# A change to a kernel

A Trainium2 kernel in raw Bass. Each change is traced through the code before it is run; then its result is given, and at the end why.

## The inputs

From the reference program:

~~~python
D_MODEL = 1024
BATCH = 1
SEQ = 512
DEPTH = 2
N_MIXERS = 2
N_POOL_LAYERS = (DEPTH + 1) // 2
N_ATTN_LAYERS = DEPTH // 2
POOL_WINDOWS = (2, 4, 8, 16)
N_POOL_GROUPS = len(POOL_WINDOWS)
POOL_GC = D_MODEL // N_POOL_GROUPS
HEAD_DIM = 64
N_HEADS = D_MODEL // HEAD_DIM
N_KV_HEADS = 4
N_GROUPS = N_HEADS // N_KV_HEADS
WINDOW = 128
BLOCK = 128
QKV_DIM = (N_HEADS + 2 * N_KV_HEADS) * HEAD_DIM
D_FF = 2816
CONV_W = 3
RMS_EPS = 1e-6
DEPTH_2 = 1
N_MIXERS_2 = 4
D_FF_2 = 4 * D_MODEL
CONV_KERNEL = 31
SHORT_CONV = 3
FOX_HEADS = 16
FOX_HEAD_DIM = D_MODEL // FOX_HEADS
Q_BLOCK = 128
GLA_HEADS = 4
GLA_DK = D_MODEL // 2
GLA_DV = D_MODEL
GLA_DK_HEAD = GLA_DK // GLA_HEADS
GLA_DV_HEAD = GLA_DV // GLA_HEADS
GLA_GATE_RANK = 16
GLA_TAU = 16.0
GLA_CHUNK = 64
_drawn_inputs = setup_inputs
def setup_inputs(seed=0):
    out = dict(first_inputs(seed))
    for name, value in second_inputs(seed + 1).items():
        if name != "x":
            out[name + "_2"] = value
    return out
def setup_inputs(seed=0):
    import zlib
    import numpy as np
    out = dict(_drawn_inputs(seed))
    spreads = {}
    factors = {'attn_b_qkv': 3.691,
     'attn_sinks': 3.156,
     'ffn_conv_b': 3.04,
     'a_b_in_2': 4.511,
     'a_ln_b_2': 5.132,
     'a_b_out_2': 3.093}
    for name, (base, spread) in spreads.items():
        noise = np.random.default_rng([zlib.crc32(name.encode()), seed]).standard_normal(out[name].shape)
        drawn = base * np.exp(spread * noise) if base else spread * noise
        out[name] = jnp.asarray(drawn.astype(out[name].dtype))
    for name, factor in factors.items():
        out[name] = (out[name] * factor).astype(out[name].dtype)
    return out
~~~

## The kernel

This version passes the check below. Parts that the changes do not touch are left out, as marked.

~~~python
from contextlib import ExitStack
import numpy as np
import concourse.bass as bass
from concourse import mybir
F32 = mybir.dt.float32
F32R = mybir.dt.float32r
ALU = mybir.AluOpType
ACT = mybir.ActivationFunctionType
AX_X = mybir.AxisListType.X
P = 128
D = 1024
T = 512
C = D // P
NBLK = T // P
EPS = 1e-6
WINDOWS = (2, 4, 8, 16)
PAD = max(WINDOWS)
HEADS, KV, HD = 16, 4, 64
REP = HEADS // KV
FF_PAIRS = 2816 // P
# ... lines 21 to 27 stand in the diff
MASKED = -1.0e30
VEC_PARTS = [("pool_b", C), ("pool_scale", C), ("g_mix0", C), ("g_mix1", C), ("g_ffn0", C), ("g_ffn1", C),
# ... lines 30 to 32 left out
VEC = {}
_at = 0
for _name, _n in VEC_PARTS:
    VEC[_name] = _at
    _at += _n
VEC_COLS = _at
CST_DIST, CST_INV, CST_ID = 0, 2 * P, 2 * P + PAD
CST_COLS = CST_ID + P
# ... lines 41 to 44 left out
        self.end_chain = chain + (2 * units if name == "pool" else units)
# ... lines 46 to 70 left out
def row(t, c):
    if isinstance(c, int):
        return t[:, c, :]
    return t[:, bass.ds(c, 1), :].rearrange("p o n -> p (o n)")
# ... lines 75 to 87 left out
def build(nc, xT, vec_in, cst_in, w_in, out):
    ph, UNITS, CHAINS = plan(w_in)
    order = list(ph.values())
    with ExitStack() as ctx:
        def sb(name, shape, dt=F32, scope=ctx):
            return scope.enter_context(nc.sbuf_tensor(name, shape, dt))
# ... lines 94 to 99 stand in the diff
        whi = sb("whi", [P, SLOTS, KT * P], F32R)
        wlo = sb("wlo", [P, SLOTS, KT * P], F32R)
        vec = sb("vec", [P, VEC_COLS])
        cst = sb("cst", [P, CST_COLS])
# ... lines 104 to 110 stand in the diff
        sq = sb("sq", [P, 2, T])
        u = sb("u", [P, 4, 2 + T])
        tmp = sb("tmp", [P, 4, T])
        gate = sb("gate", [P, 2, T])
        prod = sb("prod", [P, 2, T])
        with ExitStack() as own:
# ... lines 117 to 131 stand in the diff
            yhi = sb("yhi", [P, C, T], F32R, own)
        with ExitStack() as own:
            hv = sb("hv", [P, C, T], F32, own)
# ... lines 135 to 146 stand in the diff
        x_in = [sem(f"x_in{q}") for q in range(4)]
# ... lines 148 to 152 left out
        chain_done = sem("chain_done")
        acc_free = sem("acc_free")
        setup = sem("setup")
        xh_ready = sem("xh_ready")
        xl_ready = sem("xl_ready")
        sq_ready = sem("sq_ready")
        ssum_ready = sem("ssum_ready")
        norm_done = sem("norm_done")
        rms_ready = sem("rms_ready")
        rinv_ready = sem("rinv_ready")
        slide = sem("slide")
        pooled = sem("pooled")
# ... lines 165 to 171 left out
        qkv_ready = sem("qkv_ready")
# ... lines 173 to 186 stand in the diff
        sig_ready = sem("sig_ready")
        hc_ready = sem("hc_ready")
# ... lines 189 to 192 left out
        conv_done = sem("conv_done")
# ... lines 194 to 200 stand in the diff
        ln_scaled = sem("ln_scaled")
# ... lines 202 to 205 left out
        ident = cst[:, CST_ID:CST_ID + P]
        def v(name, e=0):
            return col(vec, VEC[name] + e)
# ... lines 209 to 217 stand in the diff
        for name in ph:
# ... lines 219 to 231 left out
        def _(sp):
# ... lines 233 to 247 left out
            last = ph["mlp_down3"]
            for c in range(C):
                sp.wait_ge(acc_free, last.chain + c + 1)
                sp.dma_start(out[:, c, :], res[:, c, :]).then_inc(stored, 16)
            sp.wait_ge(stored, 16 * C)
# ... lines 253 to 263 stand in the diff
                    last = nc.gpsimd.tensor_scalar(dgl[:, c % 2, k * P:(k + 1) * P], ident,
                                                   cwl[:, e:e + 1], None, ALU.mult)
                last.then_inc(diag_ready, 1)
        @block.tensor
        def _(pe):
# ... lines 269 to 272 left out
            def chain(p, i, k, hi, lo, count_x=None):
# ... lines 274 to 276 left out
                for t in range(p.tiles):
# ... lines 278 to 280 left out
                    mm = three(acc[k][:], whi[:, k, w], wlo[:, k, w], hi[:, t, :], lo[:, t, :],
                               t == 0, t == p.tiles - 1)
                mm.then_inc(chain_done, 1)
# ... lines 284 to 303 stand in the diff
                pe.wait_ge(act_lo, acts_before + p.tiles)
                run(pe, lambda i: [chain(p, i, k, ahi[:, buf], alo[:, buf]) for k in range(SLOTS)],
                    C // SLOTS)
            def feed_forward(kind, parts):
# ... lines 308 to 310 left out
                        down(f"{kind}_down{q - 1}", (q - 1) % 2, act0[f"{kind}_up{q - 1}"])
# ... lines 312 to 317 stand in the diff
                    c = 2 * g + o
                    if c >= 4:
                        pe.wait_ge(acc_free, c - 3)
                    for t in range(2):
                        pe.wait_ge(xl_ready, 2 * g + t + 1)
                        w = slice((2 * o + t) * P, (2 * o + t + 1) * P)
# ... lines 324 to 331 stand in the diff
            pe.wait_ge(cst_loaded, 16)
            for pr in range(2):
                for n in range(NBLK):
                    mm = nc.tensor.transpose(bank[6 + pr][:, n * P:(n + 1) * P],
                                             qkvT[:, 10 + pr, n * P:(n + 1) * P], ident)
                mm.then_inc(vT_done, 1)
            STEPS = [(n, g) for n in range(NBLK) for g in range(KV)]
            def keys(n):
                return P if n == 0 else 0
            def scores(s):
                n, g = STEPS[s]
                k0, half = keys(n), slice(HD * (g % 2), HD * (g % 2) + HD)
                if s >= 2:
                    pe.wait_ge(biased, REP * (s - 1))
                for i in range(REP):
                    o = (i % 2) * 2 * P
                    mm = nc.tensor.matmul(acc[2 * (s % 2) + i // 2][:, o + k0:o + 2 * P],
                                          qkvT[half, 4 * (g // 2) + i, n * P:(n + 1) * P],
                                          qkvT[half, 8 + g // 2, (n - 1) * P + k0:(n + 1) * P],
                                          start=True, stop=True)
# ... lines 352 to 386 stand in the diff
            feed_forward("ffn1", FF_PARTS)
            p = ph["ain"]
            def convolve(c):
                b = c % 2
                pe.wait_ge(hcl_ready, c + 1)
# ... lines 392 to 401 stand in the diff
                    pe.wait_ge(rms_ready, RR["ain"] + 2)
                pe.wait_ge(hv_ready, c + 1)
                mm = nc.tensor.matmul(norm[0][:], ones[:], hv[:, c, :], start=(c == 0), stop=(c == C - 1))
                if c == C - 1:
                    mm.then_inc(mean_done, 1)
# ... lines 407 to 436 left out
        def _(act):
# ... lines 438 to 446 left out
            def prepare(name, c, buf, reads_done):
                if name == "ain":
                    gain = col(gfm, c)
                else:
                    gain = v(GAIN[name], c)
                if reads_done:
                    act.wait_ge(chain_done, reads_done)
                nc.scalar.activation(row(xh, c), row(res, c), ACT.Copy, scale=gain).then_inc(xh_ready, 1)
                if name == "ain":
                    nc.scalar.activation(sq[:, 0, :], row(res, c), ACT.Square).then_inc(sq_ready, 1)
                    nc.scalar.activation(sq[:, 1, :], row(res, c), ACT.Square, scale=v("g_final", c))\
# ... lines 458 to 465 stand in the diff
                p = ph[name]
                def step(i):
                    for k in range(SLOTS):
                        split_hi(p.unit, i, k + AHEAD)
                        act.wait_ge(acc_free, p.chain + SLOTS * i + k + 1)
                        prepare(norm_name, SLOTS * i + k, k % 2, reads_done)
                run(act, step, C // SLOTS)
# ... lines 473 to 476 left out
            def ffn_up(name, layer, buf, first, buffer_free):
                p = ph[name]
                pair_base, act_base, q0 = pair0[name], act0[name], pair0[name] % FF_PAIRS
                def step(i):
                    for b in range(2):
                        pair = pair_base + 2 * i + b
                        for j in range(2):
# ... lines 484 to 490 stand in the diff
                            nc.scalar.activation(tmp[:, k, :], u[:, k, 2:2 + T], ACT.Identity,
                                                 scale=col(vec, par + 2), bias=col(vec, par + 3))\
# ... lines 493 to 501 left out
            def mlp_up(name, buf, first, buffer_free):
                p, act_base = ph[name], act0[name]
                def step(i):
# ... lines 505 to 511 stand in the diff
                            .then_inc(act_hi, 1)
                run(act, step, p.units // SLOTS, peel_first=bool(first))
# ... lines 514 to 528 left out
            act.dma_start(vec[:], vec_in).then_inc(vec_loaded, 16)
# ... lines 530 to 550 stand in the diff
            def qkv_step(i):
# ... lines 552 to 558 stand in the diff
                    nc.scalar.activation(row(qkvT, m), tmp[:, k, :], ACT.Identity, bias=v("b_qkv", m))\
                        .then_inc(qkv_ready, 1)
            run(act, qkv_step, 3, peel_first=True)
            for pr in range(2):
                act.wait_ge(vT_done, pr + 1)
# ... lines 564 to 578 stand in the diff
                if s >= 2:
                    act.wait_ge(pv_done, s - 1)
                for b in range(b0, 2):
# ... lines 582 to 601 stand in the diff
                .then_inc(taps_split, 1)
            p = ph["ain"]
            for c in range(C):
# ... lines 605 to 623 stand in the diff
                    act.wait_ge(sqsum_done, c - 1)
                nc.scalar.activation(sq[:, c % 2, :], hv[:, c, :], ACT.Square).then_inc(xcsq_ready, 1)
            act.wait_ge(sqsum_done, C)
            nc.scalar.activation(rms[:], norm[1][:], ACT.Sqrt, scale=1.0 / D, bias=eps[:]).then_inc(rms_ready, 1)
            for c in range(C):
                act.wait_ge(ln_scaled, c + 1)
                nc.scalar.activation(hv[:, c, :], hv[:, c, :], ACT.Silu, scale=v("ln_g", c), bias=v("ln_b", c))\
                    .then_inc(ln_silu, 1)
                act.wait_ge(ln_silu, c + 1)
                nc.scalar.activation(yhi[:, c, :], hv[:, c, :], ACT.Copy).then_inc(ln_hi, 1)
# ... lines 634 to 636 left out
        def _(dve):
            V = nc.vector
            def split_lo(base, i, k, tiles=KT):
                if isinstance(i, int) and base + SLOTS * i + k >= UNITS:
                    return
                s = k % SLOTS
                dve.wait_ge(hi_done, base + SLOTS * i + k + 1)
                V.tensor_tensor(wlo[:, s, 0:tiles * P], raw[:, s, 0:tiles * P],
                                whi[:, s, 0:tiles * P].bitcast(F32), ALU.subtract).then_inc(lo_done, 1)
            def prepare(name, c, buf, reads=True):
                gain = col(gfm, c) if name == "ain" else v(GAIN[name], c)
# ... lines 648 to 653 stand in the diff
                    dve.wait_ge(sq_ready, SQ[name] + per * c + which + 1)
                    dve.wait_ge(ssum_ready, SS[name] + per * c + which + 1)
                    V.tensor_tensor(ssum[:, which, :], ssum[:, which, :], sq[:, src, :], ALU.add)\
                        .then_inc(ssum_ready, 1)
# ... lines 658 to 678 stand in the diff
                        prepare(norm_name, c, k % 2)
                run(dve, step, C // SLOTS)
# ... lines 681 to 735 left out
            def feed_forward(kind, parts, layer, next_norm, rinv_count):
# ... lines 737 to 746 left out
                else:
# ... lines 748 to 762 stand in the diff
                    split_lo(0, 0, c // 2, 4)
# ... lines 764 to 766 left out
            def stepped(ins):
                nonlocal steps
# ... lines 769 to 797 stand in the diff
                for k in range(SLOTS):
# ... lines 799 to 801 left out
                    dve.wait_ge(chain_done, p.chain + SLOTS * i + k + 1)
                    if not isinstance(i, int):
                        dve.wait_ge(qkv_ready, SLOTS * i + k - 3)
# ... lines 805 to 863 stand in the diff
                    split_lo(p.unit, 0, 2 * c + j + AHEAD)
                    if c == 0 and j == 0:
                        dve.wait_ge(rms_ready, RR["ain"] + 1)
                        V.reciprocal(r1[:], rms[:]).then_inc(rinv_ready, 1)
                        dve.wait_ge(norm_done, ND["ain"] + 2)
                        dve.wait_ge(rinv_ready, 5)
                        V.tensor_tensor(mu[:], norm[1][:], r1[:], ALU.mult).then_inc(rinv_ready, 1)
# ... lines 871 to 879 stand in the diff
                        V.tensor_tensor(rinv[:], rinv[:], r1[:], ALU.mult).then_inc(rinv_ready, 1)
                        dve.wait_ge(rinv_ready, 9)
                    k = 2 * b + j
# ... lines 883 to 909 stand in the diff
            for c in range(C):
                V.tensor_tensor(hv[:, c, :], hv[:, c, :], rinv[:], ALU.mult).then_inc(ln_scaled, 1)
                if c >= 2:
                    dve.wait_ge(ln_hi, c - 1)
                    V.tensor_tensor(ylo[:, c - 2, :], hv[:, c - 2, :], yhi[:, c - 2, :].bitcast(F32),
                                    ALU.subtract).then_inc(ln_lo, 1)
            for c in (C - 2, C - 1):
# ... lines 917 to 923 stand in the diff
    return np.ascontiguousarray(w.reshape(k // P, P, n // P, P).transpose(2, 1, 0, 3).reshape(n // P, P, k))
def _cols(v_):
    return v_.reshape(-1, P).T
def kernel(**inputs):
# ... lines 928 to 935 left out
        at = 0
# ... lines 937 to 940 left out
    heads = [8 * pr + REP * half + i for pr in range(2) for i in range(REP) for half in range(2)]
    nq = HEADS * HD
    def by_head(t):
        return t.reshape(t.shape[:-1] + (HEADS, HD))[..., heads, :].reshape(t.shape)
# ... lines 945 to 951 stand in the diff
    for q, n in enumerate(MLP_PARTS):
# ... lines 953 to 967 left out
    vec = np.ascontiguousarray(np.concatenate([parts[name] for name, _ in VEC_PARTS], axis=1))
    dist = np.arange(P)[:, None] + P - np.arange(2 * P)[None, :]
    near = np.where((dist >= 0) & (dist < P), -dist, MASKED).astype(np.float32)
    inv = np.broadcast_to((1.0 / np.arange(1, PAD + 1)).astype(np.float32), (P, PAD))
    cst = np.ascontiguousarray(np.concatenate([near, inv, np.eye(P, dtype=np.float32)], axis=1))
# ... lines 973 to 981 left out
~~~

## The check

Each version is built for the chip and then run in the instruction-level simulator with its race detector on. The run must end, and the outputs must be finite and agree with the reference within bounds. A version can fail by a data race, a semaphore race, a deadlock, NaN or inf, wrong values, a read of memory that it has not written, or a refusal by the build. The simulator fills memory that was never written with NaN and refuses most reads of bytes that still belong to an earlier tile. The race detector takes semaphore waits and drains, with what follows from them, as order. Queue order serves between TensorE's matmuls and transposes, except in the row-tile case below; on another engine it does not order a compute instruction's write after an earlier compute instruction's read, whatever the distance. It also counts as data races, when nothing orders them, two engines on one PSUM bank and 32-partition quadrant, reads included; two matmuls from different row tiles of one tiling mode into one bank and quadrant; and two Pool instructions in which different Q7 cores both read or both write the same 16 partitions, the cores being counted from each operand's start partition. A wait on an engine's compute instruction covers its earlier compute instructions. Most reads of SBUF or PSUM bytes last written under another tensor's name are refused, padding included.

## Change 1, to the kernel above

~~~diff
--- before.py
+++ after.py
@@ -21,7 +21,7 @@
 FF_PARTS = (8, 8, 6)
 MLP_PARTS = (8, 8, 8, 8)
 TAPS = 31
-PE_TAPS = 11
+PE_TAPS = (14,) * 7 + (18,)
 SLOTS = 4
 AHEAD = 3
 KT = 8
@@ -94,6 +94,8 @@
         def sem(name):
             return ctx.enter_context(nc.semaphore(name))
         res = sb("res", [P, C, T])
+        with ExitStack() as own:
+            bias = sb("bias", [P, HEADS, 2 * P], F32, own)
         xh = sb("xh", [P, C, T], F32R)
         xl = sb("xl", [P, C, T], F32R)
         raw = sb("raw", [P, SLOTS, KT * P])
@@ -104,7 +106,7 @@
         ones = sb("ones", [P, P])
         eps = sb("eps", [P, 1])
         gfm = sb("gfm", [P, C])
-        sink8 = sb("sink8", [P, HEADS])
+        r1 = sb("r1", [P, T])
         rms = sb("rms", [P, T])
         rinv = sb("rinv", [P, T])
         ssum = sb("ssum", [P, 2, T])
@@ -117,15 +119,16 @@
             ahi = sb("ahi", [P, 2, 8, T], F32R, own)
             alo = sb("alo", [P, 2, 8, T], F32R, own)
         with ExitStack() as own:
-            zp = sb("zp", [P, 3, PAD + T], F32, own)
+            zp = sb("zp", [P, 3, 2, PAD + T], F32, own)
         with ExitStack() as own:
             ohi = sb("ohi", [P, C, T], F32R, own)
         with ExitStack() as own:
             qkvT = sb("qkvT", [P, 12, T], F32, own)
             olo = sb("olo", [P, C, T], F32R, own)
             vt = sb("vt", [P, NBLK, 2, P], F32, own)
-            prob = sb("prob", [P, 2, REP, 2 * P], F32, own)
+            prob = sb("prob", [P, 3, REP, 2 * P], F32, own)
             pT = sb("pT", [P, 2, 2, REP * P], F32, own)
+            oq = sb("oq", [P, 2, REP * HD], F32, own)
             stat = sb("stat", [P, 6, NBLK * KV, REP], F32, own)
         with ExitStack() as own:
             ylo = sb("ylo", [P, C, T], F32R, own)
@@ -135,12 +138,11 @@
             hc = sb("hc", [P, 2, TAPS - 1 + T], F32, own)
             hch = sb("hch", [P, 2, TAPS - 1 + T], F32R, own)
             hcl = sb("hcl", [P, 2, TAPS - 1 + T], F32R, own)
-            dgh = sb("dgh", [P, 2, PE_TAPS * P], F32R, own)
-            dgl = sb("dgl", [P, 2, PE_TAPS * P], F32R, own)
+            dgh = sb("dgh", [P, 2, max(PE_TAPS) * P], F32R, own)
+            dgl = sb("dgl", [P, 2, max(PE_TAPS) * P], F32R, own)
             cwh = sb("cwh", [P, C * TAPS], F32R, own)
             cwl = sb("cwl", [P, C * TAPS], F32, own)
             mu = sb("mu", [P, T], F32, own)
-            r1 = sb("r1", [P, T], F32, own)
         bank = [ctx.enter_context(nc.psum_tensor(f"bank{b}", [P, T], F32)) for b in range(8)]
         acc = bank[0:4]
         norm = bank[4:6]
@@ -173,14 +175,16 @@
         vT_done = sem("vT_done")
         v_ready = sem("v_ready")
         scores_done = sem("scores_done")
+        bias_ready = sem("bias_ready")
         biased = sem("biased")
         max_steps = sem("max_steps")
         exp_done = sem("exp_done")
         den_steps = sem("den_steps")
-        prob_ready = sem("prob_ready")
         pT_done = sem("pT_done")
         pT_ready = sem("pT_ready")
         pv_done = sem("pv_done")
+        o_scaled = sem("o_scaled")
+        oT_done = sem("oT_done")
         o_hi = sem("o_hi")
         o_lo = sem("o_lo")
         x2_ready = sem("x2_ready")
@@ -194,7 +198,6 @@
         tap_steps = sem("tap_steps")
         hv_ready = sem("hv_ready")
         mean_done = sem("mean_done")
-        mu_ready = sem("mu_ready")
         xc_ready = sem("xc_ready")
         xcsq_ready = sem("xcsq_ready")
         sqsum_done = sem("sqsum_done")
@@ -209,9 +212,9 @@
         NORMS = ["pool", "ffn0", "qkv", "ffn1", "ain", "mlp"]
         GAIN = {"pool": "g_mix0", "ffn0": "g_ffn0", "qkv": "g_mix1", "ffn1": "g_ffn1", "mlp": "g_mlp2"}
         X = {name: C * k for k, name in enumerate(NORMS)}
-        SS = {"pool": 0, "ffn0": 9, "qkv": 18, "ffn1": 27, "ain": 36, "mlp": 36 + 17}
+        SS = {"qkv": 0, "ffn1": 9, "ain": 18, "mlp": 18 + 17}
         SQ = {"pool": 0, "ffn0": 8, "qkv": 16, "ffn1": 24, "ain": 32, "mlp": 48}
-        ND = {"pool": 0, "ffn0": 1, "qkv": 2, "ffn1": 3, "ain": 4, "mlp": 6}
+        ND = {"qkv": 0, "ffn1": 1, "ain": 2, "mlp": 4}
         RR = {"pool": 0, "ffn0": 1, "qkv": 2, "ffn1": 3, "ain": 4, "mlp": 7}
         pair0, act0 = {}, {}
         pairs = acts = 0
@@ -253,11 +256,16 @@
         @block.gpsimd
         def _(pool):
             pool.wait_ge(cst_loaded, 16)
+            pool.wait_ge(chain_done, ph["qkv"].end_chain)
+            for h in range(HEADS):
+                slope = float(np.float32(2.0 ** (-8.0 / HEADS * (h + 1))))
+                nc.gpsimd.tensor_scalar(bias[:, h, :], cst[:, CST_DIST:CST_DIST + 2 * P], slope * HD ** 0.5,
+                                        None, ALU.mult).then_inc(bias_ready, 1)
             pool.wait_ge(taps_split, 2)
             for c in range(C):
                 if c >= 2:
                     pool.wait_ge(conv_done, c - 1)
-                for k in range(PE_TAPS):
+                for k in range(PE_TAPS[c]):
                     e = c * TAPS + k
                     nc.gpsimd.tensor_scalar(dgh[:, c % 2, k * P:(k + 1) * P], ident,
                                             cwh[:, e:e + 1].bitcast(F32), None, ALU.mult)
@@ -284,20 +292,23 @@
             def sum_features(name, which=0):
                 adds = 17 if name == "ain" else 9
                 pe.wait_ge(ssum_ready, SS[name] + adds)
-                if which == 0 and name != "pool":
+                if which == 0:
                     pe.wait_ge(rms_ready, RR[name])
                 nc.tensor.matmul(norm[which][:], ones[:], ssum[:, which, :], start=True, stop=True)\
                     .then_inc(norm_done, 1)
+            def sum_squares(count):
+                for c in range(C):
+                    pe.wait_ge(sq_ready, count + c + 1)
+                    mm = nc.tensor.matmul(norm[0][:], ones[:], sq[:, c % 2, :], start=(c == 0), stop=(c == C - 1))
+                    mm.then_inc(sqsum_done, 1)
             def project(name, first):
                 p = ph[name]
                 def step(i):
                     peeled = first is not None and isinstance(i, int) and i == 0
                     for k in range(SLOTS):
                         chain(p, i, k, xh, xl, X[first] if peeled and k == 0 else None)
-                        if peeled and k == 0:
+                        if peeled and k == 0 and first != "ffn0":
                             sum_features(first)
-                            if first == "ain":
-                                sum_features(first, 1)
                 run(pe, step, p.units // SLOTS, peel_first=first is not None)
             def down(name, buf, acts_before):
                 p = ph[name]
@@ -312,6 +323,7 @@
                 q = len(parts) - 1
                 down(f"{kind}_down{q}", q % 2, act0[f"{kind}_up{q}"])
             pe.wait_ge(setup, 1)
+            sum_squares(SQ["pool"])
             for g in range(4):
                 pe.wait_ge(lo_done, g + 1)
                 for o in range(2):
@@ -324,8 +336,8 @@
                         mm = three(acc[c % 4][:], whi[:, g, w], wlo[:, g, w], xh[:, 2 * g + t, :],
                                    xl[:, 2 * g + t, :], t == 0, t == 1)
                     mm.then_inc(chain_done, 1)
-                if g == 1:
-                    sum_features("pool")
+            pe.wait_ge(rms_ready, 1)
+            sum_squares(SQ["ffn0"])
             feed_forward("ffn0", FF_PARTS)
             project("qkv", "qkv")
             pe.wait_ge(qkv_ready, 12)
@@ -352,35 +364,50 @@
                 mm.then_inc(scores_done, 1)
             def transposes(s):
                 n, _ = STEPS[s]
-                pe.wait_ge(prob_ready, REP * (s + 1))
+                pe.wait_ge(exp_done, s + 1)
                 if s >= 1:
                     pe.wait_ge(pT_ready, s)
                 for b in range(keys(n) // P, 2):
                     for i in range(REP):
                         mm = nc.tensor.transpose(bank[4 + b][:, i * P:(i + 1) * P],
-                                                 prob[:, s % 2, i, b * P:(b + 1) * P], ident)
+                                                 prob[:, s % 3, i, b * P:(b + 1) * P], ident)
                 mm.then_inc(pT_done, 1)
             def values(s):
                 n, g = STEPS[s]
                 pe.wait_ge(pT_ready, s + 1)
                 if s == 0:
                     pe.wait_ge(v_ready, 2)
-                if s >= 4 and g % 2 == 0:
-                    pe.wait_ge(o_lo, s // 2 - 1)
+                else:
+                    pe.wait_ge(o_scaled, s)
                 half = slice(HD * (g % 2), HD * (g % 2) + HD)
-                for b in range(keys(n) // P, 2):
-                    mm = nc.tensor.matmul(bank[6 + (s // 2) % 2][half, :], vt[:, n - 1 + b, g // 2, half],
-                                          pT[:, s % 2, b, :], start=(b == keys(n) // P), stop=(b == 1))
+                b0 = keys(n) // P
+                for i in range(REP):
+                    for b in range(b0, 2):
+                        mm = nc.tensor.matmul(bank[6][:, i * HD:(i + 1) * HD], pT[:, s % 2, b, i * P:(i + 1) * P],
+                                              vt[:, n - 1 + b, g // 2, half], start=(b == b0), stop=(b == 1))
                 mm.then_inc(pv_done, 1)
+            def out_transposes(s):
+                pe.wait_ge(o_scaled, s + 1)
+                if s == 0:
+                    pe.wait_ge(v_ready, 2)
+                else:
+                    pe.wait_ge(o_lo, s)
+                for j in range(2):
+                    mm = nc.tensor.transpose(bank[7][:, j * P:(j + 1) * P], oq[:, s % 2, j * P:(j + 1) * P], ident)
+                mm.then_inc(oT_done, 1)
+            last = len(STEPS) - 1
             scores(0)
-            for s in range(len(STEPS)):
-                if s + 1 < len(STEPS):
-                    scores(s + 1)
-                if s >= 1:
+            scores(1)
+            for s in range(last + 3):
+                if s + 2 <= last:
+                    scores(s + 2)
+                if s <= last:
+                    transposes(s)
+                if 1 <= s <= last + 1:
                     values(s - 1)
-                transposes(s)
-            values(len(STEPS) - 1)
-            pe.wait_ge(o_lo, NBLK * 2)
+                if s >= 2:
+                    out_transposes(s - 2)
+            pe.wait_ge(o_lo, len(STEPS))
             pe.wait_ge(biased, REP * len(STEPS))
             p = ph["wo"]
             run(pe, lambda i: [chain(p, i, k, ohi, olo) for k in range(SLOTS)], p.units // SLOTS)
@@ -392,10 +419,10 @@
                 pe.wait_ge(diag_ready, c + 1)
                 if c >= 2:
                     pe.wait_ge(hv_ready, c - 1)
-                for k in range(PE_TAPS):
+                for k in range(PE_TAPS[c]):
                     w = slice(k * P, (k + 1) * P)
                     mm = three(bank[6 + b][:], dgh[:, b, w], dgl[:, b, w], hch[:, b, k:k + T],
-                               hcl[:, b, k:k + T], k == 0, k == PE_TAPS - 1)
+                               hcl[:, b, k:k + T], k == 0, k == PE_TAPS[c] - 1)
                 mm.then_inc(conv_done, 1)
             def feature_sum(c):
                 if c == 0:
@@ -458,8 +485,11 @@
                         .then_inc(sq_ready, 1)
                 else:
                     nc.scalar.activation(sq[:, buf, :], row(res, c), ACT.Square).then_inc(sq_ready, 1)
-            def root(count, which=0):
-                act.wait_ge(norm_done, count)
+            def root(name, which=0):
+                if name == "ffn0":
+                    act.wait_ge(sqsum_done, 2 * C)
+                else:
+                    act.wait_ge(norm_done, ND[name] + 1)
                 nc.scalar.activation(rms[:], norm[which][:], ACT.Sqrt, scale=1.0 / D, bias=eps[:])\
                     .then_inc(rms_ready, 1)
             def finish(name, norm_name, reads_done):
@@ -484,7 +514,7 @@
                             k = 2 * b + j
                             split_hi(p.unit, i, k + AHEAD)
                             if first and isinstance(i, int) and i == 0 and k == 0:
-                                root(ND[first] + 1)
+                                root(first)
                             par = VEC["glu"] + ((layer * FF_PAIRS + q0) * 2 + k) * 4 + 16 * i
                             act.wait_ge(acc_free, p.chain + SLOTS * i + k + 1)
                             act.wait_ge(vec_loaded, 16)
@@ -505,7 +535,7 @@
                     for k in range(SLOTS):
                         split_hi(p.unit, i, k + AHEAD)
                         if first and isinstance(i, int) and i == 0 and k == 0:
-                            root(ND[first] + 1)
+                            root(first)
                         act.wait_ge(prod_ready, act_base + SLOTS * i + k + 1)
                         act.wait_ge(chain_done, buffer_free)
                         nc.scalar.activation(row(ahi[:, buf], SLOTS * i + k), tmp[:, k, :], ACT.Copy)\
@@ -530,21 +560,24 @@
             for q in range(4):
                 act.dma_start(res[:, 2 * q:2 * q + 2, :], xT[:, 2 * q:2 * q + 2, :]).then_inc(x_in[q], 16)
             act.dma_start(cst[:], cst_in).then_inc(cst_loaded, 16)
-            act.wait_ge(setup, 1)
+            act.wait_ge(setup, 2)
             act.wait_ge(vec_loaded, 16)
             for c in range(C):
                 if c % 2 == 0:
                     act.wait_ge(x_in[c // 2], 16)
                 if c >= 2:
-                    act.wait_ge(ssum_ready, c)
+                    act.wait_ge(sqsum_done, c - 1)
                 prepare("pool", c, c % 2, 0)
                 if c in (1, 3, 5):
                     split_hi(0, 0, c // 2, 4)
-            root(1)
+            act.wait_ge(sqsum_done, C)
+            nc.scalar.activation(rms[:], norm[0][:], ACT.Sqrt, scale=1.0 / D, bias=eps[:]).then_inc(rms_ready, 1)
             for c in range(C):
                 if c % 2 == 0:
                     split_hi(0, 0, c // 2 + AHEAD, 4 if c == 0 else KT)
                 act.wait_ge(pooled, c + 1)
+                if c >= 2:
+                    act.wait_ge(sqsum_done, C + c - 1)
                 prepare("ffn0", c, c % 2, 2 * (c // 2) + 2)
             feed_forward("ffn0", FF_PARTS, 0, "qkv")
             p = ph["qkv"]
@@ -552,7 +585,7 @@
                 for k in range(SLOTS):
                     split_hi(p.unit, i, k + AHEAD)
                     if isinstance(i, int) and k == 0:
-                        root(ND["qkv"] + 1)
+                        root("qkv")
                     m = SLOTS * i + k
                     act.wait_ge(acc_free, p.chain + m + 1)
                     act.wait_ge(vec_loaded, 16)
@@ -564,15 +597,13 @@
                 nc.scalar.activation(vt[:, :, pr, :], bank[6 + pr][:].rearrange("p (n d) -> p n d", n=NBLK),
                                      ACT.Copy).then_inc(v_ready, 1)
             def exps(s):
-                n, g = s // KV, s % KV
-                k0 = P if n == 0 else 0
-                act.wait_ge(max_steps, 4 * (s + 1))
+                k0 = P if s // KV == 0 else 0
+                act.wait_ge(max_steps, 2 * (s + 1))
                 for i in range(REP):
-                    a = prob[:, s % 2, i, k0:2 * P]
-                    nc.scalar.activation(a, a, ACT.Exp, scale=HD ** -0.5, bias=stat[:, 1, s, i:i + 1],
+                    a = prob[:, s % 3, i, k0:2 * P]
+                    nc.scalar.activation(a, a, ACT.Exp, bias=stat[:, 1, s, i:i + 1],
                                          accum_out=stat[:, 3, s, i:i + 1])
-                nc.scalar.activation(stat[:, 4, s, :], stat[:, 2, s, :], ACT.Exp, scale=HD ** -0.5)\
-                    .then_inc(exp_done, 1)
+                nc.scalar.activation(stat[:, 4, s, :], stat[:, 2, s, :], ACT.Exp).then_inc(exp_done, 1)
             def copy_pT(s):
                 b0 = 1 if s // KV == 0 else 0
                 act.wait_ge(pT_done, s + 1)
@@ -582,20 +613,20 @@
                     last = nc.scalar.activation(pT[:, s % 2, b, :], bank[4 + b][:], ACT.Copy)
                 last.then_inc(pT_ready, 1)
             def out_hi(s):
-                n, pr = s // KV, (s % KV) // 2
-                act.wait_ge(pv_done, s + 1)
-                nc.scalar.activation(ohi[:, 4 * pr:4 * pr + 4, n * P:(n + 1) * P],
-                                     bank[6 + (s // 2) % 2][:].rearrange("p (i q) -> p i q", i=REP), ACT.Copy)\
+                n, g = s // KV, s % KV
+                act.wait_ge(oT_done, s + 1)
+                nc.scalar.activation(ohi[:, 2 * g:2 * g + 2, n * P:(n + 1) * P],
+                                     bank[7][:, 0:2 * P].rearrange("p (j q) -> p j q", j=2), ACT.Copy)\
                     .then_inc(o_hi, 1)
-            N = NBLK * KV
+            last = NBLK * KV - 1
             exps(0)
-            for s in range(N):
-                if s + 1 < N:
+            for s in range(last + 4):
+                if s >= 3:
+                    out_hi(s - 3)
+                if s + 1 <= last:
                     exps(s + 1)
-                if s >= 2 and s % 2 == 0:
-                    out_hi(s - 1)
-                copy_pT(s)
-            out_hi(N - 1)
+                if s <= last:
+                    copy_pT(s)
             finish("wo", "ffn1", ph["qkv"].end_chain)
             feed_forward("ffn1", FF_PARTS, 1, "ain")
             nc.scalar.activation(cwh[:], vec[:, VEC["conv_w"]:VEC["conv_w"] + C * TAPS], ACT.Copy)\
@@ -605,19 +636,17 @@
                 for j in range(2):
                     split_hi(p.unit, 0, 2 * c + j + AHEAD)
                     if c == 0 and j == 0:
-                        root(ND["ain"] + 1)
+                        root("ain")
                         act.wait_ge(rinv_ready, 7)
                         nc.scalar.activation(rms[:], rms[:], ACT.Sqrt, scale=1.0 / D, bias=eps[:])\
                             .then_inc(rms_ready, 1)
                 act.wait_ge(acc_free, p.chain + 2 * c + 2)
                 nc.scalar.activation(gate[:, c % 2, :], tmp[:, 2 * (c % 2) + 1, :], ACT.Sigmoid,
                                      bias=v("b_in", C + c)).then_inc(sig_ready, 1)
-                act.wait_ge(hc_ready, c + 1)
+                act.wait_ge(hc_ready, c + 2)
                 if c >= 2:
                     act.wait_ge(conv_done, c - 1)
                 nc.scalar.activation(hch[:, c % 2, :], hc[:, c % 2, :], ACT.Copy).then_inc(hch_ready, 1)
-            act.wait_ge(mean_done, 1)
-            nc.scalar.activation(mu[:], norm[0][:], ACT.Copy, scale=1.0 / D).then_inc(mu_ready, 1)
             for c in range(C):
                 act.wait_ge(xc_ready, c + 1)
                 if c >= 2:
@@ -648,6 +677,8 @@
                 dve.wait_ge(xh_ready, X[name] + c + 1)
                 V.scalar_tensor_tensor(row(xl, c), row(res, c), gain, row(xh, c).bitcast(F32),
                                        op0=ALU.mult, op1=ALU.subtract).then_inc(xl_ready, 1)
+                if name in ("pool", "ffn0"):
+                    return
                 for which in range(2 if name == "ain" else 1):
                     per = 2 if name == "ain" else 1
                     src = which if name == "ain" else buf
@@ -658,21 +689,25 @@
             def invert(name, k0):
                 dve.wait_ge(rms_ready, RR[name] + 1)
                 V.reciprocal(rinv[:], rms[:]).then_inc(rinv_ready, 1)
-                V.memset(ssum[:], 0.0).then_inc(ssum_ready, 1)
+                if name in SS:
+                    V.memset(ssum[:], 0.0).then_inc(ssum_ready, 1)
                 dve.wait_ge(rinv_ready, k0)
             def add_residual(p, i, k):
                 c = SLOTS * i + k
                 dve.wait_ge(chain_done, p.chain + c + 1)
                 V.tensor_tensor(row(res, c), acc[k][:], row(res, c), ALU.add).then_inc(acc_free, 1)
-            def finish(name, norm_name, bias=None):
+            def finish(name, norm_name, out_bias=None):
                 p = ph[name]
                 def step(i):
                     for k in range(SLOTS):
                         c = SLOTS * i + k
                         split_lo(p.unit, i, k + AHEAD)
-                        if bias:
+                        if out_bias:
+                            V.scalar_tensor_tensor(row(res, c), row(res, c), v("g_final", c), r1[:],
+                                                   op0=ALU.mult, op1=ALU.mult).then_inc(x2_ready, 1)
+                            dve.wait_ge(x2_ready, c + 1)
                             dve.wait_ge(chain_done, p.chain + c + 1)
-                            V.scalar_tensor_tensor(row(res, c), acc[k][:], v(bias, c), row(res, c),
+                            V.scalar_tensor_tensor(row(res, c), acc[k][:], v(out_bias, c), row(res, c),
                                                    op0=ALU.add, op1=ALU.add).then_inc(acc_free, 1)
                         else:
                             add_residual(p, i, k)
@@ -748,15 +783,12 @@
                     plain_down(f"{kind}_down{n - 1}", peel_last=True)
             V.memset(ones[:], 1.0)
             V.memset(eps[:], EPS)
-            V.memset(u[:], 0.0)
-            V.memset(zp[:], 0.0)
+            V.memset(u[:, :, 0:2], 0.0)
+            V.memset(zp[:, :, :, 0:PAD], 0.0).then_inc(setup, 1)
             V.memset(ssum[:], 0.0).then_inc(ssum_ready, 1)
-            dve.wait_ge(ssum_ready, 1)
             dve.wait_ge(vec_loaded, 16)
             V.tensor_tensor(gfm[:], vec[:, VEC["g_final"]:VEC["g_final"] + C],
-                            vec[:, VEC["g_mix2"]:VEC["g_mix2"] + C], ALU.mult)
-            V.tensor_scalar(sink8[:], vec[:, VEC["sinks"]:VEC["sinks"] + HEADS], HD ** 0.5, None, ALU.mult)\
-                .then_inc(setup, 1)
+                            vec[:, VEC["g_mix2"]:VEC["g_mix2"] + C], ALU.mult).then_inc(setup, 1)
             for c in range(C):
                 prepare("pool", c, c % 2)
                 if c in (1, 3, 5):
@@ -769,29 +801,38 @@
                 steps += 1
                 ins.then_inc(slide, 1)
                 dve.wait_ge(slide, steps)
-            z, tok = zp[:, 0, :], slice(PAD, PAD + T)
-            for c in range(C):
-                win = WINDOWS[c // 2]
-                if c % 2 == 0:
-                    split_lo(0, 0, c // 2 + AHEAD, 4 if c == 0 else KT)
-                dve.wait_ge(chain_done, c + 1)
-                V.tensor_tensor(z[:, tok], acc[c % 4][:], rinv[:], ALU.mult).then_inc(acc_free, 1)
-                dve.wait_ge(acc_free, c + 1)
+            tok = slice(PAD, PAD + T)
+            for g, win in enumerate(WINDOWS):
+                split_lo(0, 0, g + AHEAD, 4 if g == 0 else KT)
+                z, y = zp[:, 0], tmp[:, 2 * (g % 2):2 * (g % 2) + 2, :]
+                for o in range(2):
+                    c = 2 * g + o
+                    dve.wait_ge(chain_done, c + 1)
+                    V.tensor_tensor(z[:, o, tok], acc[c % 4][:], rinv[:], ALU.mult).then_inc(acc_free, 1)
+                dve.wait_ge(acc_free, 2 * g + 2)
                 src, shift, dst = z, 1, 1
                 while shift < win:
-                    stepped(V.tensor_tensor(zp[:, dst, tok], src[:, tok], src[:, PAD - shift:PAD - shift + T],
-                                            ALU.add))
-                    src, shift, dst = zp[:, dst, :], 2 * shift, 3 - dst
-                V.scalar_tensor_tensor(tmp[:, 0, :], src[:, tok], 1.0 / win, z[:, tok],
-                                       op0=ALU.mult, op1=ALU.subtract)
+                    stepped(V.tensor_tensor(zp[:, dst, :, tok], src[:, :, tok],
+                                            src[:, :, PAD - shift:PAD - shift + T], ALU.add))
+                    src, shift, dst = zp[:, dst], 2 * shift, 3 - dst
                 e = win - 1
-                stepped(V.tensor_tensor(tmp[:, 1, 0:e], src[:, PAD:PAD + e], cst[:, CST_INV:CST_INV + e], ALU.mult))
-                stepped(V.tensor_tensor(tmp[:, 0, 0:e], tmp[:, 1, 0:e], z[:, PAD:PAD + e], ALU.subtract))
-                stepped(V.tensor_scalar(tmp[:, 0, :], tmp[:, 0, :], v("pool_b", c), v("pool_scale", c),
-                                        ALU.add, ALU.mult))
-                V.tensor_tensor(res[:, c, :], res[:, c, :], tmp[:, 0, :], ALU.add).then_inc(pooled, 1)
-                dve.wait_ge(pooled, c + 1)
-                prepare("ffn0", c, c % 2)
+                inv = cst[:, CST_INV:CST_INV + e]
+                for o in range(2):
+                    V.tensor_tensor(prod[:, o, 0:e], src[:, o, PAD:PAD + e], inv, ALU.mult)
+                stepped(V.scalar_tensor_tensor(y, src[:, :, tok], 1.0 / win, z[:, :, tok],
+                                               op0=ALU.mult, op1=ALU.subtract))
+                stepped(V.tensor_tensor(y[:, :, 0:e], prod[:, :, 0:e], z[:, :, PAD:PAD + e], ALU.subtract))
+                for o in range(2):
+                    c = 2 * g + o
+                    last_step = V.tensor_scalar(y[:, o, :], y[:, o, :], v("pool_b", c), v("pool_scale", c),
+                                                ALU.add, ALU.mult)
+                stepped(last_step)
+                for o in range(2):
+                    c = 2 * g + o
+                    V.tensor_tensor(res[:, c, :], res[:, c, :], y[:, o, :], ALU.add).then_inc(pooled, 1)
+                dve.wait_ge(pooled, 2 * g + 2)
+                for o in range(2):
+                    prepare("ffn0", 2 * g + o, o)
             feed_forward("ffn0", FF_PARTS, 0, "qkv", 2)
             p = ph["qkv"]
             def qkv_step(i):
@@ -805,59 +846,58 @@
                     V.tensor_tensor(tmp[:, k, :], acc[k][:], rinv[:], ALU.mult).then_inc(acc_free, 1)
             run(dve, qkv_step, 3, peel_first=True)
             def front(s):
-                n, g = s // KV, s % KV
-                k0 = P if n == 0 else 0
+                k0, g = P if s // KV == 0 else 0, s % KV
                 dve.wait_ge(scores_done, s + 1)
-                if s >= 2:
-                    dve.wait_ge(pT_done, s - 1)
+                dve.wait_ge(bias_ready, REP * (g + 1))
+                if s >= 3:
+                    dve.wait_ge(pT_done, s - 2)
                 for i in range(REP):
-                    slope8 = float(np.float32(2.0 ** (-8.0 / HEADS * (REP * g + i + 1)))) * HD ** 0.5
-                    o = (i % 2) * 2 * P
-                    V.scalar_tensor_tensor(prob[:, s % 2, i, k0:2 * P], cst[:, CST_DIST + k0:CST_DIST + 2 * P],
-                                           slope8, acc[2 * (s % 2) + i // 2][:, o + k0:o + 2 * P],
-                                           op0=ALU.mult, op1=ALU.add).then_inc(biased, 1)
+                    o, h = (i % 2) * 2 * P, REP * g + i
+                    V.tensor_tensor_reduce(out=prob[:, s % 3, i, k0:2 * P],
+                                           in0=acc[2 * (s % 2) + i // 2][:, o + k0:o + 2 * P],
+                                           in1=bias[:, h, k0:2 * P], scale=HD ** -0.5, scalar=v("sinks", h),
+                                           op0=ALU.add, op1=ALU.max, accum_out=stat[:, 0, s, i:i + 1])\
+                        .then_inc(biased, 1)
                 dve.wait_ge(biased, REP * (s + 1))
-                V.tensor_reduce(stat[:, 0, s, :], prob[:, s % 2, :, k0:2 * P], AX_X, ALU.max).then_inc(max_steps, 1)
-                dve.wait_ge(max_steps, 4 * s + 1)
-                V.tensor_tensor(stat[:, 0, s, :], stat[:, 0, s, :], sink8[:, REP * g:REP * (g + 1)], ALU.max)\
-                    .then_inc(max_steps, 1)
-                dve.wait_ge(max_steps, 4 * s + 2)
-                V.tensor_scalar(stat[:, 1, s, :], stat[:, 0, s, :], -(HD ** -0.5), None, ALU.mult)\
-                    .then_inc(max_steps, 1)
-                V.tensor_tensor(stat[:, 2, s, :], sink8[:, REP * g:REP * (g + 1)], stat[:, 0, s, :], ALU.subtract)\
-                    .then_inc(max_steps, 1)
-            def back(s):
-                k0 = P if s // KV == 0 else 0
+                V.tensor_scalar(stat[:, 1, s, :], stat[:, 0, s, :], -1.0, None, ALU.mult).then_inc(max_steps, 1)
+                V.tensor_tensor(stat[:, 2, s, :], vec[:, VEC["sinks"] + REP * g:VEC["sinks"] + REP * (g + 1)],
+                                stat[:, 0, s, :], ALU.subtract).then_inc(max_steps, 1)
+            def out_scale(s):
                 dve.wait_ge(exp_done, s + 1)
                 V.tensor_tensor(stat[:, 4, s, :], stat[:, 3, s, :], stat[:, 4, s, :], ALU.add).then_inc(den_steps, 1)
                 dve.wait_ge(den_steps, 2 * s + 1)
                 V.reciprocal(stat[:, 5, s, :], stat[:, 4, s, :]).then_inc(den_steps, 1)
                 dve.wait_ge(den_steps, 2 * s + 2)
-                for i in range(REP):
-                    a = prob[:, s % 2, i, k0:2 * P]
-                    V.tensor_scalar(a, a, stat[:, 5, s, i:i + 1], None, ALU.mult).then_inc(prob_ready, 1)
+                dve.wait_ge(pv_done, s + 1)
+                if s >= 2:
+                    dve.wait_ge(oT_done, s - 1)
+                V.tensor_tensor(oq[:, s % 2, :].rearrange("p (i d) -> p i d", i=REP),
+                                bank[6][:, 0:REP * HD].rearrange("p (i d) -> p i d", i=REP),
+                                stat[:, 5, s, :].rearrange("p (i o) -> p i o", o=1).broadcast_to([P, REP, HD]),
+                                ALU.mult).then_inc(o_scaled, 1)
             def out_lo(s):
-                n, pr = s // KV, (s % KV) // 2
-                at = (slice(None), slice(4 * pr, 4 * pr + 4), slice(n * P, (n + 1) * P))
-                dve.wait_ge(o_hi, s // 2 + 1)
-                V.tensor_tensor(olo[at], bank[6 + (s // 2) % 2][:].rearrange("p (i q) -> p i q", i=REP),
+                n, g = s // KV, s % KV
+                at = (slice(None), slice(2 * g, 2 * g + 2), slice(n * P, (n + 1) * P))
+                dve.wait_ge(o_hi, s + 1)
+                V.tensor_tensor(olo[at], bank[7][:, 0:2 * P].rearrange("p (j q) -> p j q", j=2),
                                 ohi[at].bitcast(F32), ALU.subtract).then_inc(o_lo, 1)
-            N = NBLK * KV
+            last = NBLK * KV - 1
             front(0)
-            for s in range(N):
-                if s + 1 < N:
-                    front(s + 1)
-                if s >= 2 and s % 2 == 0:
-                    out_lo(s - 1)
-                back(s)
-            out_lo(N - 1)
+            front(1)
+            for s in range(last + 4):
+                if 2 <= s <= last + 2:
+                    out_scale(s - 2)
+                if s >= 3:
+                    out_lo(s - 3)
+                if s + 2 <= last:
+                    front(s + 2)
             finish("wo", "ffn1")
             feed_forward("ffn1", FF_PARTS, 1, "ain", 4)
             p = ph["ain"]
             dve.wait_ge(taps_split, 1)
             V.tensor_tensor(cwl[:], vec[:, VEC["conv_w"]:VEC["conv_w"] + C * TAPS], cwh[:].bitcast(F32),
                             ALU.subtract).then_inc(taps_split, 1)
-            V.memset(hc[:], 0.0).then_inc(x2_ready, 1)
+            V.memset(hc[:, :, 0:TAPS - 1], 0.0).then_inc(hc_ready, 1)
             for c in range(C):
                 b = c % 2
                 for j in range(2):
@@ -871,9 +911,6 @@
                         dve.wait_ge(rinv_ready, 6)
                         V.tensor_tensor(rms[:], mu[:], r1[:], ALU.mult).then_inc(rinv_ready, 1)
                         V.memset(ssum[:], 0.0).then_inc(ssum_ready, 1)
-                        for d in range(C):
-                            V.scalar_tensor_tensor(res[:, d, :], res[:, d, :], v("g_final", d), r1[:],
-                                                   op0=ALU.mult, op1=ALU.mult).then_inc(x2_ready, 1)
                         dve.wait_ge(rms_ready, RR["ain"] + 2)
                         V.reciprocal(rinv[:], rms[:]).then_inc(rinv_ready, 1)
                         dve.wait_ge(rinv_ready, 8)
@@ -883,27 +920,27 @@
                     dve.wait_ge(chain_done, p.chain + 2 * c + j + 1)
                     V.tensor_tensor(tmp[:, k, :], acc[k][:], rinv[:], ALU.mult).then_inc(acc_free, 1)
                 dve.wait_ge(sig_ready, c + 1)
-                dve.wait_ge(x2_ready, 1)
                 V.scalar_tensor_tensor(hc[:, b, TAPS - 1:TAPS - 1 + T], tmp[:, 2 * b, :], v("b_in", c),
                                        gate[:, b, :], op0=ALU.add, op1=ALU.mult).then_inc(hc_ready, 1)
-                dve.wait_ge(hc_ready, c + 1)
-                at = c * (TAPS - PE_TAPS)
-                V.tensor_scalar(hv[:, c, :], hc[:, b, PE_TAPS:PE_TAPS + T],
-                                v("conv_w", c * TAPS + PE_TAPS), v("conv_b", c), ALU.mult, ALU.add)\
+                dve.wait_ge(hc_ready, c + 2)
+                k0, at = PE_TAPS[c], sum(TAPS - k for k in PE_TAPS[:c])
+                V.tensor_scalar(hv[:, c, :], hc[:, b, k0:k0 + T],
+                                v("conv_w", c * TAPS + k0), v("conv_b", c), ALU.mult, ALU.add)\
                     .then_inc(tap_steps, 1)
                 dve.wait_ge(hch_ready, c + 1)
                 V.tensor_tensor(hcl[:, b, :], hc[:, b, :], hch[:, b, :].bitcast(F32), ALU.subtract)\
                     .then_inc(hcl_ready, 1)
-                for n, k in enumerate(range(PE_TAPS + 1, TAPS)):
+                for n, k in enumerate(range(k0 + 1, TAPS)):
                     dve.wait_ge(tap_steps, at + n + 1)
                     V.scalar_tensor_tensor(hv[:, c, :], hc[:, b, k:k + T], v("conv_w", c * TAPS + k),
                                            hv[:, c, :], op0=ALU.mult, op1=ALU.add).then_inc(tap_steps, 1)
-                dve.wait_ge(tap_steps, at + TAPS - PE_TAPS)
+                dve.wait_ge(tap_steps, at + TAPS - k0)
                 dve.wait_ge(conv_done, c + 1)
                 V.tensor_tensor(hv[:, c, :], bank[6 + b][:], hv[:, c, :], ALU.add).then_inc(hv_ready, 1)
-            dve.wait_ge(mu_ready, 1)
-            for c in range(C):
-                V.tensor_tensor(hv[:, c, :], hv[:, c, :], mu[:], ALU.subtract).then_inc(xc_ready, 1)
+            dve.wait_ge(mean_done, 1)
+            for c in range(C):
+                V.scalar_tensor_tensor(hv[:, c, :], norm[0][:], -1.0 / D, hv[:, c, :],
+                                       op0=ALU.mult, op1=ALU.add).then_inc(xc_ready, 1)
             dve.wait_ge(rms_ready, RR["mlp"])
             V.reciprocal(rinv[:], rms[:]).then_inc(rinv_ready, 1)
             dve.wait_ge(rinv_ready, 10)
@@ -917,7 +954,7 @@
                 dve.wait_ge(ln_hi, c + 1)
                 V.tensor_tensor(ylo[:, c, :], hv[:, c, :], yhi[:, c, :].bitcast(F32), ALU.subtract)\
                     .then_inc(ln_lo, 1)
-            finish("aout", "mlp", bias="b_out")
+            finish("aout", "mlp", out_bias="b_out")
             feed_forward("mlp", MLP_PARTS, None, None, 11)
 def _units(w):
     k, n = w.shape
@@ -945,7 +982,7 @@
     wqkv, bqkv = a["attn_w_qkv"][0], a["attn_b_qkv"][0]
     w["qkv"] = _units(np.concatenate([by_head(wqkv[:, :nq]), wqkv[:, nq:]], axis=1))
     bq = np.concatenate([by_head(bqkv[:nq]), bqkv[nq:]])
-    w["wo"] = _units(a["attn_w_o"][0].reshape(HEADS, HD, D)[heads].reshape(D, D))
+    w["wo"] = _units(a["attn_w_o"][0])
     w["ain"] = _units(a["a_w_in_2"][0].reshape(D, 2, C, P).transpose(0, 2, 1, 3).reshape(D, -1))
     w["aout"] = _units(a["a_w_out_2"][0])
     at = 0
~~~

### Trace

1. Hunks, in the diff's order.
 - `PE_TAPS` becomes per-channel: seven 14s and one 18.
 - `bias` [P,16,256] is scoped and closed before `xh`, so it shares `xh`'s 16 KiB. `r1` moves to the permanent area; `sink8` goes.
 - `zp` gains a pair dim, `prob` a third slot, and `oq` is new. `dgh`/`dgl` are sized by 18 taps.
 - Semaphores: `bias_ready`, `o_scaled`, `oT_done` come; `prob_ready`, `mu_ready` go. `SS` and `ND` are renumbered.
 - Pool builds `bias`.
 - PE: `sum_squares` for pool and ffn0 increments `sqsum_done`; values go to bank 6, out-transposes to bank 7.
 - ACT: `root(name)`, new waits on `sqsum_done`, attention reordered, `mu` copy removed.
 - DVE: the norms "pool" and "ffn0" skip `ssum`; the pool stage works in pairs; `tensor_tensor_reduce`; `out_scale`; x2 moves into `finish`; conv counts change.
 - Host: `wo` keeps its natural order.

2. Space. Fixed tensors: six of 16384 = 98304; `cst` 1600; `ones` 512; `eps` and `gfm` 36; `r1`, `rms`, `rinv` 6144; `ssum` 4096; `sq` 4096; `u` 8224; `tmp` 8192; `gate` 4096; `prod` 4096. That makes 139396, plus `vec`. The conv group: 16384 + 3·4336 + 2·18432 + 2·992 + 2048 = 70288. `VEC_PARTS` is partly left out; the names used give about 748 columns, 2992 bytes. The total is about 212676, against about 208 KiB, the usable size the Trainium skill gives. It fits narrowly on that estimate; the unseen columns prevent an exact sum.

3. `bias` over `xh`: could Pool overwrite `xh` still being read? Pool waits `chain_done, ph["qkv"].end_chain`, and PE's qkv chains follow `xl_ready`, so DVE's reads are over too. The reverse direction: ACT's next `xh` write in `finish("wo", ...)` waits `acc_free`, which DVE gives after every `front`. Both directions are closed.

4. Pool-stage sums. ACT prepares c=0,1 freely; c=2 waits `sqsum_done` 1, c=7 waits 6, the root waits 8. For ffn0, c=2 waits 9, c=7 waits 14, and `root("ffn0")` waits 16. PE `sum_squares` increments eight times per call, two calls, so the count stands at 16. Could the ffn0 wait deadlock? At c=2 ACT needs PE past all pool chains; those need at most `acc_free` 4, given by DVE in g=1 before its `prepare`. No cycle. The window reads stay in written columns: PAD memset, `tok` from the full multiply. `stepped` and the `pooled` wait order the reuse of `zp`, `tmp` and `prod`.

5. `ssum` for qkv: one memset plus 8 adds = 9 = `SS["qkv"] + 9`. `norm_done` 1 serves `ND["qkv"] + 1`. Consistent.

6. Attention, s=0: PE does scores(0), (1), (2) (the last after biased 4), then transposes(0) after exp_done 1. s=2: values(1) needs o_scaled 1, given by DVE's out_scale(0) after pv_done 1. s=3: out_transposes(1) needs o_lo 1, whose o_hi 1 follows oT_done 1. The tails reach out_transposes(15), out_hi(15), out_lo(15). No cycle. `prob` slot s%3 is reused after pT_done s-2, which is transposes(s-3); `oq` slot s%2 after oT_done s-1.

7. `ohi` shares bytes with `qkvT` rows 0–7. out_hi(s) at (n,g) writes rows 2g, 2g+1 of block n. Is a q row still to be read? Rows 0–3 serve g=0,1 and rows 4–7 serve g=2,3, so scores(s+1) is the latest reader; out_transposes(s) is issued after scores(s+4), and `oT_done` covers the earlier matmuls. Features 128(2g+j) match the natural `wo` order. The operand in `tensor_tensor_reduce` from PSUM is only `in0`, within the one-PSUM-input rule.

8. Conv: `hc` pad memset makes `hc_ready` 1, so c+2 is right on both ACT and DVE. `at` sums 17 steps per channel; the last has 13. `cwh` now lies past `alo`'s 65536, over old `oq` bytes, which ACT has waited out through `oT_done`. `dgh` overlaps ffn buffers, but `taps_split` 2 comes from DVE after the last down's `chain_done`. x2 in `finish` waits `x2_ready, c + 1` from zero, and its old memset increment is gone.

9. LayerNorm. The `mu` copy and `mu_ready` go; DVE waits `mean_done` and reads `norm[0]`, while the squares' sum ends in `norm[1]`, read by `nc.scalar.activation(rms[:], norm[1][:], ...)`. Does the semaphore guarding those squares still count from zero? ACT's lines are unchanged:
 `act.wait_ge(sqsum_done, c - 1)` for c ≥ 2, then `act.wait_ge(sqsum_done, C)`.
 They need 1 … 6, then 8. By step 4 `sqsum_done` is already 16 long before, and no printed line clears it; the new ffn0 waits (C+c-1, 2C) rely on accumulation.

10. Run by hand. c=0: Square writes `sq[:, 0, :]` after xc_ready 1. c=2: xc_ready 3, then a wait for 1, met by 16, and Square overwrites `sq[:, 0, :]`. PE's read of slot 0 for c=0 is no longer awaited. Could `xc_ready` order it? That comes from DVE's loop, which waits only `mean_done` and so precedes the square sums. After c=7 the wait for 8 is also already met, so the Sqrt reads `norm[1]` with nothing ordering it after PE's sum into that bank. PE's own loop is left out, yet `sqsum_done` was the only printed order back to ACT. The Trainium skill says engines run independently and that two on one PSUM bank and quadrant collide.

11. Weighing. Steps 3 to 8 closed; space is tight but appears to fit. The stale waits in step 9 hold on every schedule, because 16 is reached before the first layer's feed-forward. The `sq` overwrite at c=2 comes first, then the bank 5 read against PE's accumulation. The increments come from one engine in order, so a semaphore race does not describe it. Wrong values would also follow, but the race detector should report the unordered accesses first. Forecast: a data race in the LayerNorm variance.

Verdict before the run: it fails with a data race (chance of passing: 4 in 100).

### Result

The version failed with a data race.

~~~text
RaceCondition: Single-core race (core 0)
WRITE(sq) without proper synchronization with prior op READ(sq) which is PE instruction #4785, but this WRITE is only synchronized with PE instructions through #4784.
Prior Instruction I-4814 :  PE Matmult wait:S[xcsq_ready]>=1 out=[dt.float32@bank5_set:[[512, 128], [1, 512]]] in=[dt.float32@sq_set:[[1024, 128], [1, 512]], dt.float32@ones_set:[[128, 128], [1, 128]]] start_tensor_calc=True stop_tensor_calc=False tile_size=(128, 128) tile_position=(0, 0)  update:S[sqsum_done]++1
Current Instruction I-8067 : ACT Activation wait:S[sqsum_done]>=1 out=[dt.float32@sq_set:[[1024, 128], [1, 512]]] in=[dt.float32@hv_set+1024:[[4096, 128], [1, 512]], 0, 1, 0] func=ActivationFunctionType.Square  update:S[xcsq_ready]++1
~~~

## Trying a fix

Steps 9 and 10 found it: `S[sqsum_done]>=1` on I-8067 is the LayerNorm wait at c=2, which must count I-4814's increment, the seventeenth. Both LayerNorm waits need the offset `2 * C`; the pool and ffn0 waits already count from the right base.

~~~diff
--- before.py
+++ after.py
@@ -651,7 +651,7 @@
                 act.wait_ge(xc_ready, c + 1)
                 if c >= 2:
-                    act.wait_ge(sqsum_done, c - 1)
+                    act.wait_ge(sqsum_done, 2 * C + c - 1)
                 nc.scalar.activation(sq[:, c % 2, :], hv[:, c, :], ACT.Square).then_inc(xcsq_ready, 1)
-            act.wait_ge(sqsum_done, C)
+            act.wait_ge(sqsum_done, 3 * C)
             nc.scalar.activation(rms[:], norm[1][:], ACT.Sqrt, scale=1.0 / D, bias=eps[:]).then_inc(rms_ready, 1)
             for c in range(C):
~~~

The waits become 17 to 22, then 24: each covers the matmul that read the reused `sq` slot, and the last covers the whole sum in `norm[1]`. PE's LayerNorm loop, left out, likely gives eight increments, as the old waits 1 to 6 and 8 required, so no deadlock should follow. No space changes. The remaining risk is a later fault, in `finish` with the moved `x2_ready` step or in the final values; their printed counts agree. Chance of passing: 88 in 100.

The patched version passed the check.

The run confirms both offsets, 17 to 22 and 24, and with them at least the eight LayerNorm increments that the forecast guessed for PE's left-out loop; no later fault showed. The patched version was not run on a chip. The patch cures the fault, adds no more order than the slot reuse and the finished sum need, and gives up nothing of the change. The offset on the last wait was not tested alone.

## Why change 1 failed

The deciding rule comes from the code's counts: a wait for at least a count, once earlier increments have met it, does not wait for the instructions that give the later ones. Before the change, LayerNorm's two waits were the only printed uses of `sqsum_done`, so targets from zero held. On a chip, which this was not run on, an early Sqrt could meet PE in one bank, a collision by the Trainium skill's PSUM page.

The trace in hindsight. The forecast of the trace was right, and for the right reason. Steps 4, 9 and 10 decided it and hold: they give the count already reached, the stale targets and the first slot overwritten.

Step 2's space estimate rested on partly unseen `VEC_PARTS`, and step 10 on PE's left-out square-sum loop. The message supplied the wait and update of that loop's first matmul, and the build and run settle the space doubt. The second access that step 10 named, the Sqrt reading `norm[1]` early, was not reported; the patched version orders it with `3 * C`.

To carry over. When a change reuses an existing counting semaphore for earlier work, list every later wait on it and add the new increments to the target of each that is meant to wait for work counted after them; such a target left counting from zero can be met by the new increments, and then it does not order the work that it was meant to wait for.
